# A change to a kernel

A Trainium2 kernel in Tile. Each change is traced through the code before it is run; then its result is given, and at the end why.

## The inputs

From the reference program:

~~~python
D_MODEL = 1024
BATCH = 1
SEQ = 512
DEPTH = 1
GM_W = 512
GM_GROUPS = 4
GM_CHUNK = 128
ML_H = 4
ML_DH = 128
ML_W = ML_H * ML_DH
ML_CHUNK = 64
CONV_K = 4
NSA_H = 8
NSA_G = 2
NSA_R = NSA_H // NSA_G
NSA_DH = 64
NSA_W = NSA_H * NSA_DH
NSA_KV = NSA_G * NSA_DH
NSA_NB = 3
CMP_BLOCK = 32
CMP_STRIDE = 16
SEL_BLOCK = 64
TOP_N = 8
WINDOW = 512
NSA_QC = 32
N_BRANCH = 3
D_FF = 4 * D_MODEL
EPS = 1e-6
NEG = -1e30
BIG = 1e4
F32 = jnp.float32
SPLIT_SIZES = (GM_W, GM_W, ML_W, ML_W, ML_W, ML_W, ML_H, ML_H, NSA_W, NSA_KV, NSA_KV, NSA_KV, NSA_KV, NSA_KV, NSA_KV, NSA_H * NSA_NB, D_MODEL, D_MODEL, D_MODEL)
P_TOTAL = sum(SPLIT_SIZES)
kernel_name = 'hybrid_gmlp_mlstm_nsa_block'
_first_inputs = setup_inputs
_narrow_inputs = setup_inputs
~~~

The reference program's inputs, by name, type and shape:

~~~text
x: float32 [1, 512, 1024]
c: float32 [1, 1024]
g_norm1: float32 [1, 1024]
g_norm2: float32 [1, 1024]
w_ada: float32 [1, 1024, 6144]
b_ada: float32 [1, 6144]
w_in: float32 [1, 1024, 7456]
gm_ln_g: float32 [1, 512]
gm_ln_b: float32 [1, 512]
gm_ws: float32 [1, 4, 128, 128]
gm_bs: float32 [1, 4, 128]
ml_conv_w: float32 [1, 4, 1024]
ml_conv_b: float32 [1, 1024]
ml_gate_b: float32 [1, 8]
ml_norm_g: float32 [1, 512]
nsa_pe_k: float32 [1, 32, 64]
nsa_pe_v: float32 [1, 32, 64]
nsa_phi_k1: float32 [1, 2048, 64]
nsa_phi_k2: float32 [1, 64, 64]
nsa_phi_v1: float32 [1, 2048, 64]
nsa_phi_v2: float32 [1, 64, 64]
w_up_a: float32 [1, 512, 1024]
w_up_b: float32 [1, 512, 1024]
w_up_c: float32 [1, 512, 1024]
w_out: float32 [1, 1024, 1024]
w_mlp1: float32 [1, 1024, 4096]
w_mlp2: float32 [1, 4096, 1024]
g_final: float32 [1024]
~~~

## The kernel

This version passes the check below. Parts that the changes do not touch are left out, as marked.

~~~python
from contextlib import ExitStack
import concourse.bass as bass
import concourse.tile as tile
from concourse import mybir
from concourse.masks import make_identity
from concourse._compat import with_exitstack
F32 = mybir.dt.float32
F32R = mybir.dt.float32r
AF = mybir.ActivationFunctionType
ALU = mybir.AluOpType
AX = mybir.AxisListType
P = 128
S = 512
D = 1024
KD = D // P
NT = S // P
FF = 4096
NF = FF // P
EPS = 1e-6
NEG = -1e33
GELU_C = 0.7978845608028654
GELU_A = 0.044715
ML_SCALE = 128.0 ** -0.5
SPLIT_SB = (0,1,2,3)
SLOPES = [2.0 ** (-(h + 1)) for h in range(8)]
V_C, V_G1, V_G2, V_SH1, V_SC1, V_SH2, V_SC2, V_CB, V_CW, V_PEK, V_PEV, V_LNG, V_LNB, V_NG, V_N = (
    0, 8, 16, 24, 32, 40, 48, 56, 64, 96, 128, 160, 164, 168, 172)
R_GB, R_BS = 0, 8
ZT_NKC, ZT_NVC, ZT_GU, ZT_MQK, ZT_SIG = 0, 1, 2, 6, 14
def boff(tb):
    return tb * (tb + 1) // 2 * P
def doff(sb):
    return [0, 512, 896, 1152][sb]
@with_exitstack
def trunk_kernel(ctx: ExitStack, tc: tile.TileContext, x, vecs, rows, late_rows, ada1, w_ada,
                 w_early, w_zt, w_tok, w_small, phi1, phi2, ws_t, w_up, w_out, w_m1, w_m2, out):
    nc = tc.nc
    V, A, G, T = nc.vector, nc.scalar, nc.gpsimd, nc.tensor
    const = ctx.enter_context(tc.tile_pool(name="const", bufs=1))
    stream = ctx.enter_context(tc.tile_pool(name="stream", bufs=2))
    small = ctx.enter_context(tc.tile_pool(name="small", bufs=2))
    psum = ctx.enter_context(tc.tile_pool(name="psum", bufs=2, space=bass.MemoryType.PSUM))
    work = ctx.enter_context(tc.tile_pool(name="work", bufs=1))
    nsa_scope, first_scope, win_scope, gm_scope, ml_scope = [ExitStack() for _ in range(5)]
    nsa = nsa_scope.enter_context(tc.tile_pool(name="nsa", bufs=1, reuse_waits="tile"))
    first = first_scope.enter_context(tc.tile_pool(name="first", bufs=1, reuse_waits="tile"))
    SLOTS = {"h": 16, "yc": 8, "kv": 20, "mr": 8}
    def page(tag, name, dt=F32, width=S):
        t = work.tile([P, 520 if tag == "kv" else S], dt, name=name, tag=tag, bufs=SLOTS[tag])
        return t[:, :width]
    def temp(pool, name, tag, bufs, dt=F32, width=S):
        return pool.tile([P, width], dt, name=name, tag=tag, bufs=bufs)
    def bank(tag, name):
        return psum.tile([P, 512], F32, name=name, tag=tag)
    def f(ap):
        return ap.bitcast(F32)
    def split(hi, lo, src, scale=None):
        if scale is None:
            A.copy(hi, src)
            V.tensor_tensor(lo, src, f(hi), op=ALU.subtract)
        else:
            A.activation(hi, src, AF.Copy, scale=scale)
            V.scalar_tensor_tensor(lo, src, scale, f(hi), op0=ALU.mult, op1=ALU.subtract)
    def load(src, cols):
        raw = stream.tile([P, D], F32, name="w_raw", tag="raw", bufs=3)
        nc.sync.dma_start(raw[:, :cols], src)
        return raw[:, :cols]
    def chunk(src, cols=D, pool_lo=False):
        raw = load(src, cols)
        hi = stream.tile([P, D], F32R, name="w_hi", tag="hi")[:, :cols]
        lo = stream.tile([P, D], F32R, name="w_lo", tag="lo")[:, :cols]
        A.copy(hi, raw)
        (G if pool_lo else V).tensor_tensor(lo, raw, f(hi), op=ALU.subtract)
        return hi, lo
    def mm3(ps, ah, al, bh, bl, first, last):
        T.matmul(ps, ah, bh, start=first, stop=False)
        T.matmul(ps, ah, bl, start=False, stop=False)
        T.matmul(ps, al, bh, start=False, stop=last)
    def rstd_of(ss, n, name, scale=1.0 / D):
        r = small.tile([P, n], F32, name=name)
        V.tensor_scalar(r, ss, scale, EPS, op0=ALU.mult, op1=ALU.add)
        G.tensor_tensor(r, r, mhalf[:, 0:r.shape[1]], op=ALU.pow)
        return r
    def tsl(tb):
        return slice(tb * P, (tb + 1) * P)
    vec = const.tile([P, V_N], F32, name="vec")
    nc.sync.dma_start(vec, vecs)
    xt = []
    for tb in range(NT):
        pr = []
        for hf in range(2):
# ... lines 92 to 95 left out
    ident = const.tile([P, P], F32, name="ident")
    make_identity(nc, ident)
    mhalf = const.tile([P, 16], F32, name="mhalf")
    G.memset(mhalf, -0.5)
    ones = const.tile([P, P], F32, name="ones")
    V.memset(ones, 1.0)
    cond = const.tile([P, KD], F32, name="cond")
    cth = small.tile([P, KD], F32, name="cth")
    A.activation(cth, vec[:, V_C:V_C + 8], AF.Tanh, scale=0.5)
    V.scalar_tensor_tensor(cth, cth, 1.0, vec[:, V_C:V_C + 8], op0=ALU.add, op1=ALU.mult)
    V.tensor_scalar(cond, cth, 0.5, None, op0=ALU.mult)
    bsc1 = nsa.tile([P, 8], F32, name="bsc1")
    V.tensor_scalar(bsc1, vec[:, V_SC1:V_SC1 + 8], 1.0, None, op0=ALU.add)
    ss1 = small.tile([P, NT, 2], F32, name="ss1")
    xT = [first.tile([P, 4, S], F32, name=f"xT{hf}") for hf in range(2)]
    for tb in range(NT):
        for hf in range(2):
# ... lines 113 to 125 left out
    ssum = small.tile([P, NT], F32, name="ssum")
    V.tensor_tensor(ssum, ss1[:, :, 0], ss1[:, :, 1], op=ALU.add)
    r1 = rstd_of(ssum, NT, "r1")
    rb = first.tile([P, S], F32, name="rb")
    dg = first.tile([P, S], F32, name="dg")
    for tb in range(NT):
        V.tensor_scalar(dg[:, tsl(tb)], ident, r1[:, tb:tb + 1], None, op0=ALU.mult)
    hh, hl = [], []
# ... lines 134 to 145 left out
        acc = temp(first, "ada_acc", "acc", 2, width=D)
        prod = [acc[:, i * 256:(i + 1) * 256] for i in (1, 2, 3)]
        acc = acc[:, 0:256]
# ... lines 149 to 155 left out
        G.tensor_tensor(prod[0], prod[0], prod[1], op=ALU.add)
        G.tensor_tensor(prod[0], prod[0], prod[2], op=ALU.add)
        V.tensor_tensor(acc, acc, prod[0], op=ALU.add)
        accs_[j] = [(acc, ones[:, 0:1])]
    def early_h(j):
        tp = bank("T", "ada_T")
# ... lines 162 to 170 left out
        ab = small.tile([P, 2], F32, name="ab")
# ... lines 172 to 176 left out
        A.activation(hi, h, AF.Identity, bias=ab[:, 1:2])
# ... lines 178 to 180 left out
    with tc.manual_schedule(engines={mybir.EngineType.PE}):
# ... lines 182 to 194 left out
    master = nsa.tile([P, 512], F32, name="master")
    G.iota(master, pattern=[[1, 512]], base=-384, channel_multiplier=-1, allow_small_or_imprecise_dtypes=True)
    G.affine_select(out=master, in_=master, pattern=[[-1, 512]], compare_op=ALU.is_ge, fill=NEG, base=384,
                    channel_multiplier=1)
    cmaster = nsa.tile([P, NT, 32], F32, name="cmaster")
    G.iota(cmaster, pattern=[[-128, NT], [16, 32]], base=0, channel_multiplier=-1,
           allow_small_or_imprecise_dtypes=True)
    G.tensor_scalar(cmaster, cmaster, 15.5, None, op0=ALU.add)
    G.affine_select(out=cmaster, in_=cmaster, pattern=[[128, NT], [-16, 32]], compare_op=ALU.is_ge, fill=NEG,
                    base=-31, channel_multiplier=1)
    flag = const.tile([P, 1], F32, name="flag")
    G.memset(flag, 1.0)
    G.affine_select(out=flag, in_=flag, pattern=[[0, 1]], compare_op=ALU.is_ge, fill=0.0, base=-31,
                    channel_multiplier=1)
    dmask = const.tile([P, P], F32, name="dmask")
    G.memset(dmask, 0.0)
    G.affine_select(out=dmask, in_=dmask, pattern=[[1, P]], compare_op=ALU.is_ge, fill=-NEG, base=0,
                    channel_multiplier=-1)
    p2 = nsa.tile([64, 192], F32, name="p2")
    nc.sync.dma_start(p2, phi2)
    gb = nsa.tile([P, 8], F32, name="gb")
    nc.sync.dma_start(gb, rows[R_GB:R_GB + 8].partition_broadcast(P))
    def zt(n, pool_lo=False):
        wh, wl = chunk(w_zt[n], D, pool_lo)
        ps = bank("mm", "zt")
        for k in range(KD):
            mm3(ps, wh[:, tsl(k)], wl[:, tsl(k)], hh[k], hl[k], k == 0, k == KD - 1)
        return ps
    def ztok(n, evac, pool_lo=True):
        ps = [bank("mm", "ztok") for _ in range(2)]
        for c in range(2):
            wh, wl = chunk(w_tok[n * 2 + c], D, pool_lo)
            for tb in range(NT):
                o = ps[tb // 2][:, (tb % 2) * 256:(tb % 2) * 256 + 256]
                for kk in range(4):
                    k = 4 * c + kk
                    ws_ = slice(kk * 256, (kk + 1) * 256)
                    T.matmul(o, hh[k][:, tsl(tb)], wh[:, ws_], start=k == 0 and tb % 2 == 0, stop=False)
                    T.matmul(o, hl[k][:, tsl(tb)], wh[:, ws_], start=False, stop=False)
                    T.matmul(o, hh[k][:, tsl(tb)], wl[:, ws_], start=False, stop=k == KD - 1 and tb % 2 == 1)
            if c == 0:
                yield 1
        for tb in range(NT):
            evac(tb, ps[tb // 2][:, (tb % 2) * 256:(tb % 2) * 256 + 256])
        yield 1
    Q2 = [page("kv", f"q2_{h}", F32R) for h in range(8)]
    Khh, Kll = {}, {}
    def evac_q(h):
        ps = early[h // 2]
        r = (h % 2) * 64
        o = 64 - r
        A.activation(Q2[h][r:r + 64, :], ps[r:r + 64, :], AF.Copy, scale=0.125)
        V.scalar_tensor_tensor(Q2[h][o:o + 64, :], ps[r:r + 64, :], 0.125, f(Q2[h][r:r + 64, :]), op0=ALU.mult,
                               op1=ALU.subtract)
    def evac_k(br, g):
        ps = early[4 + br]
        Khh[br, g] = page("kv", "khh", F32R)
        Kll[br, g] = page("kv", "kll", F32R)
        r = g * 64
        o = 64 - r
        A.copy(Khh[br, g][r:r + 64, :], ps[r:r + 64, :])
        A.copy(Khh[br, g][o:o + 64, :], ps[r:r + 64, :])
        V.tensor_tensor(Kll[br, g][r:r + 64, :], ps[r:r + 64, :], f(Khh[br, g][r:r + 64, :]), op=ALU.subtract)
        V.tensor_copy(Kll[br, g][o:o + 64, :], f(Kll[br, g][r:r + 64, :]))
    for h in range(8):
        evac_q(h)
    for br in range(2):
        for g in range(2):
            evac_k(br, g)
    vc = []
    kch = nsa.tile([P, 64], F32R, name="kch")
    kcl = nsa.tile([P, 64], F32R, name="kcl")
    wins = {}
    first_scope.close()
    cw = win_scope.enter_context(tc.tile_pool(name="cw", bufs=1, reuse_waits="tile"))
    def windows(n, ps, pe):
        w = temp(cw, "win", "win", 2, width=D).rearrange("p (m g c) -> p m g c", m=16, g=2)
        G.memset(w[:, :, :, 31:32], 0.0)
        for g in range(2):
# ... lines 274 to 282 left out
    def halves(name, src, eng):
        t = temp(cw, name, name, 2, F32R, width=2 * D).rearrange("p (m s c) -> p m s c", m=16, s=2)
        A.copy(t[:, :, 0, :], src)
        eng.tensor_tensor(t[:, :, 1, :], src, f(t[:, :, 0, :]), op=ALU.subtract)
        return t
# ... lines 288 to 290 left out
    def compress(n):
        hp = bank("S", "hid")
        for m in range(16):
            T.matmul(hp[:, :128], phis[n][:, m].rearrange("p s c -> p (s c)"),
                     wins[n][:, m].rearrange("p s c -> p (s c)"), start=m == 0, stop=m == 15)
        hs = small.tile([64, 64], F32, name="c_hid")
        t1 = small.tile([64, 64], F32, name="c_t1")
        A.copy(t1, hp[64:128, :64])
        V.tensor_tensor(t1, t1, hp[:64, 64:128], op=ALU.add)
        V.tensor_tensor(hs, t1, hp[:64, :64], op=ALU.add)
        V.tensor_tensor(t1, hs, hs, op=ALU.mult)
        V.tensor_scalar(t1, t1, GELU_A, 1.0, op0=ALU.mult, op1=ALU.add)
        V.tensor_tensor(t1, t1, hs, op=ALU.mult)
        A.activation(t1, t1, AF.Tanh, scale=GELU_C)
        V.scalar_tensor_tensor(t1, t1, 1.0, hs, op0=ALU.add, op1=ALU.mult)
        V.tensor_scalar(hs, t1, 0.5, None, op0=ALU.mult)
        if n == 0:
            kp = bank("S", "kcmp")
            T.matmul(kp[:, :64], p2[:, 0:128], hs, start=True, stop=True)
            split(kch, kcl, kp[:, :64])
            return
        for g in range(2):
            hr = small.tile([64, 4, 32], F32, name="c_rep")
            V.tensor_copy(hr, hs[:, g * 32:(g + 1) * 32].unsqueeze(1).to_broadcast([64, 4, 32]))
            vp = bank("S", "vcmp")
            T.matmul(vp[:, :64], hr.rearrange("e r c -> e (r c)"), p2[:, 128:192], start=True, stop=True)
            vv = nsa.tile([P, 128], F32R, name=f"vc{g}")
            split(vv[:, 0:64], vv[:, 64:128], vp[:, :64])
            vc.append(vv)
    windows(0, zt(ZT_NKC, pool_lo=True), V_PEK)
    windows(1, zt(ZT_NVC, pool_lo=True), V_PEV)
    V2 = [page("kv", f"v2_{tb}", F32R).rearrange("p (b g e) -> p b g e", b=2, g=2) for tb in range(NT)]
    V32 = [nsa.tile([P, 2, 2, 128], F32, name=f"v32_{tb}") for tb in range(NT)]
    mg = const.tile([P, NT, 8], F32, name="mg")
    gate = const.tile([P, NT, 24], F32, name="gate")
    gv3 = gate.rearrange("p t (h b) -> p t h b", b=3)
    sm = [bank(t, "sm") for t in ("mm", "mm", "acc", "acc")]
    for c, (k0, k1) in enumerate(((0, 3), (3, 6), (6, 8))):
        wh, wl = chunk(w_small[:, k0 * 288:k1 * 288], (k1 - k0) * 288, pool_lo=True)
        for tb in range(NT):
            for k in range(k0, k1):
                ws_ = slice((k - k0) * 288, (k - k0 + 1) * 288)
                T.matmul(sm[tb][:, :288], hh[k][:, tsl(tb)], wh[:, ws_], start=k == 0, stop=False)
                T.matmul(sm[tb][:, :288], hl[k][:, tsl(tb)], wh[:, ws_], start=False, stop=False)
                T.matmul(sm[tb][:, :288], hh[k][:, tsl(tb)], wl[:, ws_], start=False, stop=k == KD - 1)
    for tb in range(NT):
        src = sm[tb][:, 0:256].rearrange("p (b g e) -> p b g e", b=2, g=2)
        V.tensor_copy(V32[tb][:, :, :, 0:64], src)
        G.memset(V32[tb][:, :, :, 64:128], 0.0)
        split(V2[tb][:, :, :, 0:64], V2[tb][:, :, :, 64:128], V32[tb][:, :, :, 0:64])
        V.tensor_tensor(mg[:, tb, :], sm[tb][:, 256:264], gb, op=ALU.add)
        A.activation(gate[:, tb, :], sm[tb][:, 264:288], AF.Tanh, scale=0.5)
    V.tensor_scalar(gate, gate, 1.0, 0.5, op0=ALU.add, op1=ALU.mult)
    V.tensor_scalar(gv3[:, 0, :, 0], gv3[:, 0, :, 0], flag, None, op0=ALU.mult)
    compress(0)
    compress(1)
    win_scope.close()
    att = nsa_scope.enter_context(tc.tile_pool(name="att", bufs=1, reuse_waits="tile"))
    ych = [None] * 4
    ycl = [None] * 4
    pc = {}
    def cmp_scores(g):
        cb = temp(nsa, "cbias", "cb", 1)
        for r in range(4):
            V.tensor_scalar(cb.rearrange("p (t r c) -> p t r c", t=4, r=4)[:, :, r, :], cmaster,
                            SLOPES[g * 4 + r], None, op0=ALU.mult)
        sp = bank("S", "cS")
        for r in range(4):
            for tb in range(NT):
                o = (tb * 4 + r) * 32
                q = Q2[g * 4 + r][:, tsl(tb)]
                T.matmul(sp[:, o:o + 32], q, kch[:, g * 32:(g + 1) * 32], start=True, stop=False)
                T.matmul(sp[:, o:o + 32], q, kcl[:, g * 32:(g + 1) * 32], start=False, stop=True)
        cs = cb
        V.tensor_tensor(cs, sp, cb, op=ALU.add)
        c3 = cs.rearrange("p (n c) -> p n c", c=32)
        cm = small.tile([P, 16], F32, name="cmx")
        V.tensor_reduce(cm, c3, axis=AX.X, op=ALU.max)
        V.tensor_tensor(c3, c3, cm.unsqueeze(2).to_broadcast([P, 16, 32]), op=ALU.subtract)
        A.activation(cs, cs, AF.Exp)
        V.tensor_reduce(cm, c3, axis=AX.X, op=ALU.add)
        V.reciprocal(cm, cm)
        cg = small.tile([P, 16], F32, name="cgate")
        V.tensor_tensor(cg.rearrange("p (t r) -> p t r", t=4), cm.rearrange("p (t r) -> p t r", t=4),
                        gv3[:, :, g * 4:(g + 1) * 4, 0], op=ALU.mult)
        V.tensor_tensor(c3, c3, cg.unsqueeze(2).to_broadcast([P, 16, 32]), op=ALU.mult)
        tp = bank("T", "cT")
        for tb in range(NT):
            T.transpose(tp[:, tsl(tb)], cs[:, tsl(tb)], ident)
        pch, pcl = temp(att, "pch", "pc", 2, F32R), temp(att, "pcl", "pc", 2, F32R)
        split(pch, pcl, tp)
        pc[g] = (pch, pcl)
    bias_of = {}
    accs = {}
    yraw = {}
    def weights(h, br):
        g = h // 4
        if br == 0:
            bias_of[h] = temp(att, "bias", "bias", 2)
            G.tensor_scalar(bias_of[h], master, SLOPES[h], None, op0=ALU.mult)
        bias = bias_of[h]
        sb_ = temp(att, "scores", "sb", 3, width=1280)
        mx = small.tile([P, NT], F32, name="mx", bufs=3)
        sums = small.tile([P, NT], F32, name="sums", bufs=3)
        for tb in range(NT):
            n = (tb + 1) * P
            sp = bank("S", "S")
            q = Q2[h][:, tsl(tb)]
            T.matmul(sp[:, :n], q, Khh[br, g][:, :n], start=True, stop=False)
            T.matmul(sp[:, :n], q, Kll[br, g][:, :n], start=False, stop=True)
            V.tensor_tensor_reduce(out=sb_[:, boff(tb):boff(tb) + n], in0=sp[:, :n], in1=bias[:, 512 - n:],
                                   scale=1.0, scalar=-3e38, op0=ALU.add, op1=ALU.max, accum_out=mx[:, tb:tb + 1])
        V.tensor_scalar(mx, mx, -1.0, None, op0=ALU.mult)
        for tb in range(NT):
            b = sb_[:, boff(tb):boff(tb) + (tb + 1) * P]
            A.activation(b, b, AF.Exp, bias=mx[:, tb:tb + 1], accum_out=sums[:, tb:tb + 1])
        V.reciprocal(sums, sums)
        V.tensor_tensor(sums, sums, gv3[:, :, h, br + 1], op=ALU.mult)
        for tb in range(NT):
            n = (tb + 1) * P
            b = sb_[:, boff(tb):boff(tb) + n]
            if tb % 2 == 0:
                G.tensor_tensor(b, b, sums[:, tb:tb + 1].to_broadcast([P, n]), op=ALU.mult)
            else:
                V.tensor_scalar(b, b, sums[:, tb:tb + 1], None, op0=ALU.mult)
        return sb_
    def values(h, br, sb_):
        g, r = divmod(h, 4)
        pr = slice(r * 32, r * 32 + 32)
        if br == 0:
            accs[h] = bank("acc", "pv")
            T.matmul(accs[h], vc[g][pr, :], pc[g][0][pr, :], start=True, stop=False)
            T.matmul(accs[h], vc[g][pr, :], pc[g][1][pr, :], start=False, stop=False)
        acc = accs[h]
        for sb in range(NT):
            c0 = sb * P
            tp = bank("T", "pT")
            for tb in range(sb, NT):
                T.transpose(tp[:, tsl(tb)], sb_[:, boff(tb) + c0:boff(tb) + c0 + P], ident)
            last = br == 1 and sb == NT - 1
            if sb in SPLIT_SB:
                ph, pl = temp(att, "pt_hi", "pt", 8, F32R), temp(att, "pt_lo", "pt", 8, F32R)
                split(ph[:, c0:], pl[:, c0:], tp[:, c0:])
                vv = V2[sb][:, br, g, :]
                T.matmul(acc[:, c0:], vv, ph[:, c0:], start=False, stop=False)
                T.matmul(acc[:, c0:], vv, pl[:, c0:], start=False, stop=last)
            else:
                pt = temp(att, "pt", "pt", 8)
                A.copy(pt[:, c0:], tp[:, c0:])
                T.matmul(acc[:, c0:], V32[sb][:, br, g, :], pt[:, c0:], start=False, stop=last)
        if br == 0:
            return
        i = h // 2
        if h % 2 == 0:
            yraw[i] = [temp(att, "y_c", "y_c", 2) for _ in range(2)]
        for part, y in enumerate(yraw[i]):
            A.copy(y[(h % 2) * 64:(h % 2) * 64 + 64, :], acc[part * 64:part * 64 + 64, :])
        if h % 2 == 1:
            y, y2 = yraw[i]
            G.tensor_tensor(y, y, y2, op=ALU.add)
            ych[i], ycl[i] = page("yc", "yc_hi", F32R), page("yc", "yc_lo", F32R)
            A.copy(ych[i], y)
            G.tensor_tensor(ycl[i], y, f(ych[i]), op=ALU.subtract)
    gvr = [None] * 4
    gur = [None] * 4
    yah = [None] * 4
    yal = [None] * 4
    def evac_gv(half):
        def ev(tb, ps):
            if half == 0:
                gvr[tb] = page("mr", "gv")
            A.copy(gvr[tb][:, half * 256:half * 256 + 256], ps)
        return ev
    def gelu2(ts):
        tmp = [temp(gm, "g_tmp", "tmp", 6) for _ in ts]
        for t, u in zip(ts, tmp):
            A.activation(u, t, AF.Square)
        for t, u in zip(ts, tmp):
            V.tensor_scalar(u, u, GELU_A, 1.0, op0=ALU.mult, op1=ALU.add)
        for t, u in zip(ts, tmp):
            V.tensor_tensor(u, u, t, op=ALU.mult)
            A.activation(u, u, AF.Tanh, scale=GELU_C)
        for t, u in zip(ts, tmp):
            V.scalar_tensor_tensor(t, u, 1.0, t, op0=ALU.add, op1=ALU.mult)
    def gmlp():
        gelu2(gvr)
        yield
        gelu2(gur)
        yield
        st = small.tile([P, NT, 2], F32, name="gst")
        for tb in range(NT):
            s6 = small.tile([P, 6], F32, name="g_s6", bufs=4)
            V.bn_stats(s6, gvr[tb])
            V.bn_aggr(st[:, tb, :], s6)
        rs = rstd_of(st[:, :, 1], NT, "g_rs", scale=0.25)
        V.tensor_scalar(rs, rs, 0.5, None, op0=ALU.mult)
        yield
        vh, vl = [], []
        for tb in range(NT):
            V.tensor_scalar(gvr[tb], gvr[tb], st[:, tb, 0:1], rs[:, tb:tb + 1], op0=ALU.subtract, op1=ALU.mult)
            vh.append(page("kv", "gv_hi", F32R))
            vl.append(page("kv", "gv_lo", F32R))
            split(vh[tb], vl[tb], gvr[tb])
        yield
        for g in range(4):
            gs = tsl(g)
            ps = bank("S", "mix")
            for c in range(NT):
                mm3(ps[:, tsl(c)], vh[c][:, gs], vl[c][:, gs], wsh[:, gs], wsl[:, gs], True, True)
            y = temp(gm, "y_a", "tmp", 6)
            V.scalar_tensor_tensor(y.rearrange("p (c t) -> p c t", c=4), ps.rearrange("p (c t) -> p c t", c=4),
                                   vec[:, V_LNG + g:V_LNG + g + 1],
                                   bsr[:, gs].unsqueeze(1).to_broadcast([P, 4, P]), op0=ALU.mult, op1=ALU.add)
            V.tensor_tensor(y, y, gur[g], op=ALU.mult)
            yah[g], yal[g] = page("mr", "ya_hi", F32R), page("mr", "ya_lo", F32R)
            split(yah[g], yal[g], y, scale=0.5)
            yield
    bias_t = const.tile([P, 10, 4], F32, name="d_bias")
    em = const.tile([P, NT, 4], F32, name="em")
    mprow = const.tile([4, S], F32, name="mprow")
    def mlstm_gates():
        lf, e, u, w = [small.tile([P, NT, 4], F32, name=f"lf{i}", bufs=1) for i in range(4)]
        fg = mg[:, :, 4:8]
        V.tensor_scalar(e, fg, -1.0, None, op0=ALU.mult)
        V.tensor_tensor(e, e, fg, op=ALU.min)
        A.activation(e, e, AF.Exp)
        V.tensor_scalar(u, e, 1.0, None, op0=ALU.add)
        V.tensor_scalar(w, u, -1.0, None, op0=ALU.add)
        V.tensor_tensor(w, e, w, op=ALU.subtract)
        V.reciprocal(lf, u)
        V.tensor_tensor(w, w, lf, op=ALU.mult)
        A.activation(u, u, AF.Ln)
        V.tensor_tensor(u, u, w, op=ALU.add)
        V.scalar_tensor_tensor(lf, fg, 0.0, u, op0=ALU.min, op1=ALU.subtract)
        def row(name):
            return temp(gm, name, "row", 4)[:4, :]
        lfr, ir, br = row("lfr"), row("ir"), row("br")
        for dst, src in ((lfr, lf), (ir, mg)):
            tp = bank("T", "gT")
            for tb in range(NT):
                T.transpose(tp[:4, tsl(tb)], src[:, tb, 0:4], ident)
            V.tensor_copy(dst, tp[:4, :])
        for tb in range(NT):
            V.tensor_tensor_scan(br[:, tsl(tb)], ones[:4, :], lfr[:, tsl(tb)], 0.0, ALU.mult, ALU.add)
        mr = row("mr")
        V.tensor_tensor_scan(mr, lfr, ir, 0.0, ALU.add, ALU.max)
        V.tensor_tensor(mprow, mr, br, op=ALU.subtract)
        yield
        tq = bank("T", "gT2")
        for tb in range(NT):
            T.transpose(tq[:, 40 + tb * 4:44 + tb * 4], mr[:, tsl(tb)], ident[:4, :4])
        cur = ir
        n = 0
        V.tensor_tensor(cur, ir, br, op=ALU.subtract)
        for dl in range(NT):
            if dl:
                w4 = (NT - dl) * P
                V.tensor_tensor(cur[:, :w4].rearrange("h (b t) -> h b t", t=P),
                                cur[:, :w4].rearrange("h (b t) -> h b t", t=P),
                                br.rearrange("h (b t) -> h b t", t=P)[:, dl - 1:NT - 1, P - 1:P].to_broadcast(
                                    [4, NT - dl, P]), op=ALU.add)
            for sb in range(NT - dl):
                T.transpose(tq[:, n * 4:n * 4 + 4], cur[:, tsl(sb)], ident[:4, :4])
                n += 1
        V.tensor_copy(bias_t.rearrange("p n h -> p (n h)"), tq[:, :40])
        A.activation(em.rearrange("p t h -> p (t h)"), tq[:, 40:56], AF.Exp, scale=-1.0)
        yield
# ... lines 558 to 561 left out
    den = const.tile([P, NT, 4], F32, name="den")
    qk = {}
    ready = set()
    def evac_mv(half):
        def ev(tb, ps):
            if half == 0:
                mvh[tb] = page("kv", "mv_hi", F32R, 520).rearrange("p (h e) -> p h e", h=4)
                mvl[tb] = page("kv", "mv_lo", F32R)
            hs = slice(2 * half, 2 * half + 2)
            split(mvh[tb][:, hs, 0:128], mvl[tb][:, half * 256:half * 256 + 256].rearrange("p (h e) -> p h e", h=2),
                  ps.rearrange("p (h e) -> p h e", h=2))
            A.copy(mvh[tb][:, hs, 128:130], onez[:, 0:2].unsqueeze(1).to_broadcast([P, 2, 2]))
        return ev
    def evac_og(half):
        def ev(tb, ps):
            if half == 0:
                og[tb] = temp(post, "og", "og", 4)
            o = og[tb][:, half * 256:half * 256 + 256]
            A.activation(o, ps, AF.Tanh, scale=0.5)
        return ev
# ... lines 582 to 584 left out
        A.activation(y, ps, AF.Identity, scale=cw(3), bias=vec[:, V_CB + i:V_CB + i + 1])
# ... lines 586 to 588 left out
        A.activation(th, y, AF.Tanh, scale=0.5)
        V.scalar_tensor_tensor(y, th, 1.0, y, op0=ALU.add, op1=ALU.mult)
# ... lines 591 to 603 left out
        for sb in range(NT):
# ... lines 605 to 609 left out
        ph, pl = temp(ml_, "p_hi", "p_hi", 2, F32R, width=1280), temp(ml_, "p_lo", "p_lo", 2, F32R, width=1280)
        (qh, ql), (kh, kl) = qk[h], qk[4 + h]
        for sb in range(NT):
# ... lines 613 to 640 left out
    mst = const.tile([P, NT, 4, 2], F32, name="m_st")
    def head_stats(h):
        for tb in range(NT):
            s6 = small.tile([P, 6], F32, name="m_s6", bufs=4)
            V.bn_stats(s6, nums[tb][:, tsl(h)])
            V.bn_aggr(mst[:, tb, h, :], s6)
    def chain(*gens):
        for g_ in gens:
            yield from g_
    def mlstm_out():
        r = small.tile([P, NT, 4], F32, name="m_r", bufs=1)
        v = small.tile([P, NT, 4], F32, name="m_v", bufs=1)
        V.tensor_scalar(r, den, -1.0, None, op0=ALU.mult)
        V.tensor_tensor(r, r, den, op=ALU.max)
        V.tensor_tensor(r, r, em, op=ALU.max)
        V.reciprocal(r, r)
        V.tensor_tensor(v, mst[:, :, :, 1], r, op=ALU.mult)
        V.tensor_tensor(v, v, r, op=ALU.mult)
        V.tensor_scalar(v, v, EPS, None, op0=ALU.add)
        G.tensor_tensor(v.rearrange("p t h -> p (t h)"), v.rearrange("p t h -> p (t h)"), mhalf, op=ALU.pow)
        V.tensor_tensor(r, r, v, op=ALU.mult)
        yield
        for tb in range(NT):
# ... lines 664 to 678 left out
    mh, ml = [None] * 8, [None] * 8
    def merge(b, yh, yl, pool_lo=True):
        for jp in range(4):
            sig = []
            for u in range(2):
                ps = zt(ZT_SIG + b * 8 + 2 * jp + u, pool_lo)
                s_ = temp(post, "sig", "sig", 2)
                A.activation(s_, ps, AF.Tanh, scale=0.5)
                sig.append(s_)
                yield 1
            wh, wl = chunk(w_up[b][jp], D, pool_lo)
            for u in range(2):
                j = 2 * jp + u
                ps = bank("mm", "up")
                for k in range(4):
                    mm3(ps, wh[:, tsl(u * 4 + k)], wl[:, tsl(u * 4 + k)], yh[k], yl[k], k == 0, k == 3)
                if macc[j] is None:
                    macc[j] = temp(post, "merged", "m", 8)
                    V.scalar_tensor_tensor(macc[j], sig[u], 1.0, ps, op0=ALU.add, op1=ALU.mult)
                else:
                    V.scalar_tensor_tensor(sig[u], sig[u], 1.0, ps, op0=ALU.add, op1=ALU.mult)
                    V.tensor_tensor(macc[j], macc[j], sig[u], op=ALU.add)
                if b == 1:
                    t_ = "yc" if j < 4 else "mr"
                    mh[j], ml[j] = page(t_, "merged_hi", F32R), page(t_, "merged_lo", F32R)
                    split(mh[j], ml[j], macc[j], scale=0.5)
            yield 1
    def fill_gmlp():
        for hf in range(2):
            yield from ztok(hf, evac_gv(hf))
        for g in range(4):
            ps = zt(ZT_GU + g, True)
            gur[g] = page("mr", "gu")
            A.copy(gur[g], ps)
            yield 1
    def fill_mv():
        for half in range(2):
            yield from ztok(2 + half, evac_mv(half))
    def fill_og():
        for half in range(2):
            yield from ztok(4 + half, evac_og(half))
    def run(gen, n=1):
        for _ in range(n):
            next(gen, None)
    fill = fill_gmlp()
    steps = [(h, br) for h in range(8) for br in range(2)]
    pend = None
    for n, (h, br) in enumerate(steps):
        if n % 8 == 0:
            cmp_scores(h // 4)
        sb_ = weights(h, br)
        if n % 2 == 0:
            run(fill)
        if pend is not None:
            values(*pend)
        pend = (h, br, sb_)
    values(*pend)
    nsa_scope.close()
    post = ctx.enter_context(tc.tile_pool(name="post", bufs=1, reuse_waits="tile"))
    gm = gm_scope.enter_context(tc.tile_pool(name="gm", bufs=1, reuse_waits="tile"))
    onez = const.tile([P, 2], F32, name="onez")
    G.memset(onez[:, 0:1], 1.0)
    G.memset(onez[:, 1:2], 0.0)
    ngh = const.tile([P, 4], F32, name="ngh")
    V.tensor_scalar(ngh, vec[:, V_NG:V_NG + 4], 0.5, None, op0=ALU.mult)
    bsr = gm.tile([P, 512], F32, name="bsr")
# ... lines 745 to 747 left out
    G.affine_select(out=wst.rearrange("p (g t) -> p g t", g=4), in_=wst.rearrange("p (g t) -> p g t", g=4),
                    pattern=[[0, 4], [1, P]], compare_op=ALU.is_ge, fill=0.0, base=0, channel_multiplier=-1)
    wsh = gm.tile([P, 512], F32R, name="wsh")
    wsl = gm.tile([P, 512], F32R, name="wsl")
    wp = bank("T", "ws_sum")
    T.matmul(wp, ones, wst, start=True, stop=True)
    for g in range(4):
        V.scalar_tensor_tensor(bsr[:, tsl(g)], wp[:, tsl(g)], vec[:, V_LNB + g:V_LNB + g + 1], bsr[:, tsl(g)],
                               op0=ALU.mult, op1=ALU.add)
    split(wsh, wsl, wst)
    side = chain(mlstm_gates(), gmlp())
    mv = fill_mv()
    mc = merge(2, ych, ycl)
    for n in range(4):
        run(mv)
        run(side)
    for _ in side:
        run(mc)
    gm_scope.close()
    ml_ = ml_scope.enter_context(tc.tile_pool(name="ml", bufs=1, reuse_waits="tile"))
    ma = merge(0, yah, yal)
    both = chain(mc, ma)
    for h in range(4):
        for i in (h, 4 + h):
            ps = zt(ZT_MQK + i, True)
            run(both)
            conv(i, ps)
        head_weights(h)
        run(both)
        if h:
            head_values(h - 1)
            head_stats(h - 1)
        run(both)
    og_ = fill_og()
    run(og_, 2)
    head_values(3)
    head_stats(3)
    run(og_, 2)
    for _ in mlstm_out():
        run(both)
    for _ in both:
        pass
    ml_scope.close()
    late = ctx.enter_context(tc.tile_pool(name="late", bufs=1, reuse_waits="tile"))
    def ada_acc(piece):
        acc = [late.tile([P, S], F32, name="ada2", tag="ada2", bufs=2) for _ in range(2)]
        for k in range(KD):
            raw = late.tile([P, D], F32, name="ada_raw", tag="araw", bufs=2)
# ... lines 796 to 805 left out
    def ada_cols(piece, dst, add):
        for acc in ada_acc(piece):
            if acc is None:
                yield
        tp = bank("T", "ada_c")
        for j in range(8):
            T.matmul(tp[:, 2 * j:2 * j + 2], acc[j // 4][:, tsl(j % 4)], ones[:, 0:2], start=True, stop=True)
        V.tensor_tensor(dst, tp[:, 0:16:2], add, op=ALU.add)
        yield
    gts_ = {}
    def ada_bcast(piece, row):
        for acc in ada_acc(piece):
# ... lines 818 to 820 left out
        for hf in range(2):
            r = late.tile([P, S], F32, name="gt", tag="gt", bufs=2)
# ... lines 823 to 829 left out
    ab2 = const.tile([P, 2, 8], F32, name="ab2")
    def modulation():
        yield from ada_bcast(2, 0)
        yield from ada_cols(3, ab2[:, 1, :], vec[:, V_SH2:V_SH2 + 8])
        yield from ada_cols(4, ab2[:, 0, :], vec[:, V_SC2:V_SC2 + 8])
        V.scalar_tensor_tensor(ab2[:, 0, :], ab2[:, 0, :], 1.0, vec[:, V_G2:V_G2 + 8], op0=ALU.add, op1=ALU.mult)
    mod = modulation()
    for _ in merge(1, ybh, ybl):
        run(mod, 2)
    for _ in mod:
        pass
    x1 = [[page("h", "x1") for _ in range(2)] for _ in range(NT)]
    for tb in range(NT):
        for hf in range(2):
            nc.sync.dma_start(x1[tb][hf], x[tsl(tb), hf * 512:(hf + 1) * 512])
    def lm(name, dt):
        return temp(post, name, "m", 8, dt)
    def lw(name, dt):
        return temp(late, name, "w", 8, dt)
    def lkv(name, dt):
        return page("kv", name, dt)
    def tok_gemm(chunks, ah, al, finish, tags, held=None):
        ps = [bank(t, "tok") for t in tags]
        n = len(chunks)
        nh = len(held) // 4 if held else 0
        def step(tb, k, wh, wl):
            T.matmul(ps[tb], ah[k][:, tsl(tb)], wh, start=k == 0, stop=False)
            T.matmul(ps[tb], al[k][:, tsl(tb)], wh, start=False, stop=False)
            T.matmul(ps[tb], ah[k][:, tsl(tb)], wl, start=False, stop=k == 2 * n - 1)
# ... lines 859 to 871 left out
        for tb in range(NT):
# ... lines 873 to 875 left out
    def add_out(hf, gt, ss=None, then=None):
        def fin(tb, ps):
            t = temp(post, "o_tmp", "sig", 2)
            V.tensor_tensor(t, ps, gt[hf], op=ALU.mult)
            V.tensor_tensor(x1[tb][hf], x1[tb][hf], t, op=ALU.add)
            if ss is not None:
                A.activation(t, x1[tb][hf], AF.Square, accum_out=ss[:, tb, hf:hf + 1])
            if then is not None:
                then(tb)
        return fin
    ss2 = small.tile([P, NT, 2], F32, name="ss2")
    hh2 = [page("kv", "h2_hi", F32R) for _ in range(KD)]
    hl2 = [page("kv", "h2_lo", F32R) for _ in range(KD)]
    def rstd_block(ss, tb, name):
        s_ = small.tile([P, 1], F32, name=name + "s", bufs=4)
        V.tensor_tensor(s_, ss[:, tb, 0:1], ss[:, tb, 1:2], op=ALU.add)
        r = small.tile([P, 1], F32, name=name, bufs=4)
        V.tensor_scalar(r, s_, 1.0 / D, EPS, op0=ALU.mult, op1=ALU.add)
        G.tensor_tensor(r, r, mhalf[:, 0:r.shape[1]], op=ALU.pow)
        return r
    def norm2(tb):
        r = rstd_block(ss2, tb, "r2")
        for hf in range(2):
# ... lines 899 to 912 left out
    ss3 = small.tile([P, NT, 2], F32, name="ss3")
    gfin = [page("h", "gfin") for _ in range(2)]
    for hf in range(2):
        nc.sync.dma_start(gfin[hf], late_rows[2 * D + hf * 512:2 * D + (hf + 1) * 512].partition_broadcast(P))
    mod = ada_bcast(5, 1)
    def final(tb):
        r = rstd_block(ss3, tb, "r3")
        for hf in range(2):
            V.scalar_tensor_tensor(x1[tb][hf], x1[tb][hf], r, gfin[hf], op0=ALU.mult, op1=ALU.mult)
            nc.sync.dma_start(out[tsl(tb), hf * 512:(hf + 1) * 512], x1[tb][hf])
# ... lines 923 to 939 left out
        for hf in range(2):
# ... lines 941 to 949 left out
    def cols(v):
        return v.reshape(-1, P).T
    def tiles_t(w):
        k, n = w.shape
        return w.reshape(k // P, P, n // P, P).transpose(2, 1, 0, 3).reshape(n // P, P, k)
    def tiles_k(w):
        k, n = w.shape
        return w.reshape(k // 256, 2, P, n // 512, 512).transpose(3, 0, 2, 1, 4).reshape(-1, P, 1024)
# ... lines 958 to 969 left out
    at = 0
# ... lines 971 to 976 left out
    w_zt = tiles_t(np.concatenate([o["nkc"], o["nvc"], o["gu"], o["mq"], o["mk"], o["ga"], o["gb"], o["gc"]], axis=1))
    w_tok = np.concatenate([o["gv"], o["mv"], o["mo"]], axis=1)
    w_tok = w_tok.reshape(2, 4, P, 6, 256).transpose(3, 0, 2, 1, 4).reshape(12, P, D)
# ... lines 980 to 994 left out
def kernel(**inputs):
# ... lines 996 to 1001 left out
    for name, a in packed.items():
        a = np.ascontiguousarray(a)
        arrays[f"in_{name}"] = a
        args.append(nc.dram_tensor(f"in_{name}", a.shape, mybir.dt.from_np(a.dtype), kind="ExternalInput").ap())
    args.append(nc.dram_tensor("out_0", (S, D), F32, kind="ExternalOutput").ap())
# ... lines 1007 to 1011 left out
~~~

## The check

Each version is built for the chip and then run in the instruction-level simulator with its race detector on. The run must end, and the outputs must be finite and agree with the reference within bounds. A version can fail by a data race, a semaphore race, a deadlock, NaN or inf, wrong values, a read of memory that it has not written, or a refusal by the build. The simulator fills memory that was never written with NaN and refuses most reads of bytes that still belong to an earlier tile. Tile gives a tile its slot at its first write; tiles of one tag take their slots in the order in which the code first writes them, while other ready work may be reordered; a deadlock over slots is found when the kernel is built. The race detector takes semaphore waits and drains, with what follows from them, as order. Queue order serves between TensorE's matmuls and transposes, except in the row-tile case below; on another engine it does not order a compute instruction's write after an earlier compute instruction's read, whatever the distance. It also counts as data races, when nothing orders them, two engines on one PSUM bank and 32-partition quadrant, reads included; two matmuls from different row tiles of one tiling mode into one bank and quadrant; and two Pool instructions in which different Q7 cores both read or both write the same 16 partitions, the cores being counted from each operand's start partition. A wait on an engine's compute instruction covers its earlier compute instructions. Most reads of SBUF or PSUM bytes last written under another tensor's name are refused, padding included.

## Change 1, to the kernel above

~~~diff
--- before.py
+++ after.py
@@ -21,6 +21,8 @@
 GELU_C = 0.7978845608028654
 GELU_A = 0.044715
 ML_SCALE = 128.0 ** -0.5
+SB_BUFS = 3
+PRE_FILL = 16
 SPLIT_SB = (0,1,2,3)
 SLOPES = [2.0 ** (-(h + 1)) for h in range(8)]
 V_C, V_G1, V_G2, V_SH1, V_SC1, V_SH2, V_SC2, V_CB, V_CW, V_PEK, V_PEV, V_LNG, V_LNB, V_NG, V_N = (
@@ -237,8 +239,14 @@
         for tb in range(NT):
             evac(tb, ps[tb // 2][:, (tb % 2) * 256:(tb % 2) * 256 + 256])
         yield 1
-    Q2 = [page("kv", f"q2_{h}", F32R) for h in range(8)]
+    Q2 = {}
     Khh, Kll = {}, {}
+    for g in range(2):
+        for h in range(4 * g, 4 * g + 4):
+            Q2[h] = page("kv", f"q2_{h}", F32R)
+        for br in range(2):
+            Khh[br, g] = page("kv", "khh", F32R)
+            Kll[br, g] = page("kv", "kll", F32R)
     def evac_q(h):
         ps = early[h // 2]
         r = (h % 2) * 64
@@ -248,8 +256,6 @@
                                op1=ALU.subtract)
     def evac_k(br, g):
         ps = early[4 + br]
-        Khh[br, g] = page("kv", "khh", F32R)
-        Kll[br, g] = page("kv", "kll", F32R)
         r = g * 64
         o = 64 - r
         A.copy(Khh[br, g][r:r + 64, :], ps[r:r + 64, :])
@@ -342,17 +348,13 @@
         A.activation(gate[:, tb, :], sm[tb][:, 264:288], AF.Tanh, scale=0.5)
     V.tensor_scalar(gate, gate, 1.0, 0.5, op0=ALU.add, op1=ALU.mult)
     V.tensor_scalar(gv3[:, 0, :, 0], gv3[:, 0, :, 0], flag, None, op0=ALU.mult)
-    compress(0)
-    compress(1)
-    win_scope.close()
-    att = nsa_scope.enter_context(tc.tile_pool(name="att", bufs=1, reuse_waits="tile"))
     ych = [None] * 4
     ycl = [None] * 4
     pc = {}
     def cmp_scores(g):
         cb = temp(nsa, "cbias", "cb", 1)
         for r in range(4):
-            V.tensor_scalar(cb.rearrange("p (t r c) -> p t r c", t=4, r=4)[:, :, r, :], cmaster,
+            G.tensor_scalar(cb.rearrange("p (t r c) -> p t r c", t=4, r=4)[:, :, r, :], cmaster,
                             SLOPES[g * 4 + r], None, op0=ALU.mult)
         sp = bank("S", "cS")
         for r in range(4):
@@ -363,82 +365,91 @@
                 T.matmul(sp[:, o:o + 32], q, kcl[:, g * 32:(g + 1) * 32], start=False, stop=True)
         cs = cb
         V.tensor_tensor(cs, sp, cb, op=ALU.add)
+        yield
         c3 = cs.rearrange("p (n c) -> p n c", c=32)
         cm = small.tile([P, 16], F32, name="cmx")
         V.tensor_reduce(cm, c3, axis=AX.X, op=ALU.max)
         V.tensor_tensor(c3, c3, cm.unsqueeze(2).to_broadcast([P, 16, 32]), op=ALU.subtract)
+        yield
         A.activation(cs, cs, AF.Exp)
+        yield
         V.tensor_reduce(cm, c3, axis=AX.X, op=ALU.add)
         V.reciprocal(cm, cm)
         cg = small.tile([P, 16], F32, name="cgate")
         V.tensor_tensor(cg.rearrange("p (t r) -> p t r", t=4), cm.rearrange("p (t r) -> p t r", t=4),
                         gv3[:, :, g * 4:(g + 1) * 4, 0], op=ALU.mult)
         V.tensor_tensor(c3, c3, cg.unsqueeze(2).to_broadcast([P, 16, 32]), op=ALU.mult)
+        yield
         tp = bank("T", "cT")
         for tb in range(NT):
             T.transpose(tp[:, tsl(tb)], cs[:, tsl(tb)], ident)
         pch, pcl = temp(att, "pch", "pc", 2, F32R), temp(att, "pcl", "pc", 2, F32R)
         split(pch, pcl, tp)
         pc[g] = (pch, pcl)
-    bias_of = {}
-    accs = {}
-    yraw = {}
-    def weights(h, br):
-        g = h // 4
-        if br == 0:
-            bias_of[h] = temp(att, "bias", "bias", 2)
-            G.tensor_scalar(bias_of[h], master, SLOPES[h], None, op0=ALU.mult)
-        bias = bias_of[h]
-        sb_ = temp(att, "scores", "sb", 3, width=1280)
-        mx = small.tile([P, NT], F32, name="mx", bufs=3)
-        sums = small.tile([P, NT], F32, name="sums", bufs=3)
-        for tb in range(NT):
-            n = (tb + 1) * P
-            sp = bank("S", "S")
-            q = Q2[h][:, tsl(tb)]
-            T.matmul(sp[:, :n], q, Khh[br, g][:, :n], start=True, stop=False)
-            T.matmul(sp[:, :n], q, Kll[br, g][:, :n], start=False, stop=True)
-            V.tensor_tensor_reduce(out=sb_[:, boff(tb):boff(tb) + n], in0=sp[:, :n], in1=bias[:, 512 - n:],
-                                   scale=1.0, scalar=-3e38, op0=ALU.add, op1=ALU.max, accum_out=mx[:, tb:tb + 1])
-        V.tensor_scalar(mx, mx, -1.0, None, op0=ALU.mult)
-        for tb in range(NT):
+        yield
+    bias_of, accs, yraw, step_ = {}, {}, {}, {}
+    def scores(n, tb):
+        h, br = divmod(n, 2)
+        if tb == 0:
+            if br == 0:
+                bias_of[h] = temp(att, "bias", "bias", 2)
+                G.tensor_scalar(bias_of[h], master, SLOPES[h], None, op0=ALU.mult)
+            mx = small.tile([P, NT], F32, name="mx", bufs=3)
+            sums = small.tile([P, NT], F32, name="sums", bufs=3)
+            step_[n] = (temp(att, "scores", "sb", SB_BUFS, width=1280), mx, sums)
+        sb_, mx, _ = step_[n]
+        n_ = (tb + 1) * P
+        sp = bank("S", "S")
+        q = Q2[h][:, tsl(tb)]
+        T.matmul(sp[:, :n_], q, Khh[br, h // 4][:, :n_], start=True, stop=False)
+        T.matmul(sp[:, :n_], q, Kll[br, h // 4][:, :n_], start=False, stop=True)
+        V.tensor_tensor_reduce(out=sb_[:, boff(tb):boff(tb) + n_], in0=sp[:, :n_], in1=bias_of[h][:, 512 - n_:],
+                               scale=1.0, scalar=-3e38, op0=ALU.add, op1=ALU.max, accum_out=mx[:, tb:tb + 1])
+        if tb == NT - 1:
+            V.tensor_scalar(mx, mx, -1.0, None, op0=ALU.mult)
+    def exps(n, tb):
+        sb_, mx, sums = step_[n]
+        b = sb_[:, boff(tb):boff(tb) + (tb + 1) * P]
+        A.activation(b, b, AF.Exp, bias=mx[:, tb:tb + 1], accum_out=sums[:, tb:tb + 1])
+    def scale(n, t0, t1):
+        h, br = divmod(n, 2)
+        sb_, _, sums = step_[n]
+        V.reciprocal(sums[:, t0:t1], sums[:, t0:t1])
+        V.tensor_tensor(sums[:, t0:t1], sums[:, t0:t1], gv3[:, t0:t1, h, br + 1], op=ALU.mult)
+        for tb in range(t0, t1):
             b = sb_[:, boff(tb):boff(tb) + (tb + 1) * P]
-            A.activation(b, b, AF.Exp, bias=mx[:, tb:tb + 1], accum_out=sums[:, tb:tb + 1])
-        V.reciprocal(sums, sums)
-        V.tensor_tensor(sums, sums, gv3[:, :, h, br + 1], op=ALU.mult)
-        for tb in range(NT):
-            n = (tb + 1) * P
-            b = sb_[:, boff(tb):boff(tb) + n]
-            if tb % 2 == 0:
-                G.tensor_tensor(b, b, sums[:, tb:tb + 1].to_broadcast([P, n]), op=ALU.mult)
-            else:
-                V.tensor_scalar(b, b, sums[:, tb:tb + 1], None, op0=ALU.mult)
-        return sb_
-    def values(h, br, sb_):
+            V.tensor_scalar(b, b, sums[:, tb:tb + 1], None, op0=ALU.mult)
+    pts_ = {}
+    def turn(n, sb):
+        sb_ = step_[n][0]
+        c0 = sb * P
+        tp = bank("T", "pT")
+        for tb in range(sb, NT):
+            T.transpose(tp[:, tsl(tb)], sb_[:, boff(tb) + c0:boff(tb) + c0 + P], ident)
+        if sb in SPLIT_SB:
+            ph, pl = temp(att, "pt_hi", "pt", 8, F32R), temp(att, "pt_lo", "pt", 8, F32R)
+            split(ph[:, c0:], pl[:, c0:], tp[:, c0:])
+            pts_[n, sb] = (ph, pl)
+        else:
+            pt = temp(att, "pt", "pt", 8)
+            A.copy(pt[:, c0:], tp[:, c0:])
+            pts_[n, sb] = (pt,)
+    def apply(n, sb):
+        h, br = divmod(n, 2)
         g, r = divmod(h, 4)
-        pr = slice(r * 32, r * 32 + 32)
-        if br == 0:
+        if br == 0 and sb == 0:
+            pr = slice(r * 32, r * 32 + 32)
             accs[h] = bank("acc", "pv")
             T.matmul(accs[h], vc[g][pr, :], pc[g][0][pr, :], start=True, stop=False)
             T.matmul(accs[h], vc[g][pr, :], pc[g][1][pr, :], start=False, stop=False)
         acc = accs[h]
-        for sb in range(NT):
-            c0 = sb * P
-            tp = bank("T", "pT")
-            for tb in range(sb, NT):
-                T.transpose(tp[:, tsl(tb)], sb_[:, boff(tb) + c0:boff(tb) + c0 + P], ident)
-            last = br == 1 and sb == NT - 1
-            if sb in SPLIT_SB:
-                ph, pl = temp(att, "pt_hi", "pt", 8, F32R), temp(att, "pt_lo", "pt", 8, F32R)
-                split(ph[:, c0:], pl[:, c0:], tp[:, c0:])
-                vv = V2[sb][:, br, g, :]
-                T.matmul(acc[:, c0:], vv, ph[:, c0:], start=False, stop=False)
-                T.matmul(acc[:, c0:], vv, pl[:, c0:], start=False, stop=last)
-            else:
-                pt = temp(att, "pt", "pt", 8)
-                A.copy(pt[:, c0:], tp[:, c0:])
-                T.matmul(acc[:, c0:], V32[sb][:, br, g, :], pt[:, c0:], start=False, stop=last)
-        if br == 0:
+        c0 = sb * P
+        last = br == 1 and sb == NT - 1
+        t = pts_.pop((n, sb))
+        vv = (V2 if len(t) == 2 else V32)[sb][:, br, g, :]
+        for p_ in t:
+            T.matmul(acc[:, c0:], vv, p_[:, c0:], start=False, stop=last and p_ is t[-1])
+        if not last:
             return
         i = h // 2
         if h % 2 == 0:
@@ -449,7 +460,7 @@
             y, y2 = yraw[i]
             G.tensor_tensor(y, y, y2, op=ALU.add)
             ych[i], ycl[i] = page("yc", "yc_hi", F32R), page("yc", "yc_lo", F32R)
-            A.copy(ych[i], y)
+            G.tensor_copy(ych[i], y)
             G.tensor_tensor(ycl[i], y, f(ych[i]), op=ALU.subtract)
     gvr = [None] * 4
     gur = [None] * 4
@@ -703,42 +714,97 @@
                     mh[j], ml[j] = page(t_, "merged_hi", F32R), page(t_, "merged_lo", F32R)
                     split(mh[j], ml[j], macc[j], scale=0.5)
             yield 1
-    def fill_gmlp():
-        for hf in range(2):
-            yield from ztok(hf, evac_gv(hf))
-        for g in range(4):
-            ps = zt(ZT_GU + g, True)
-            gur[g] = page("mr", "gu")
-            A.copy(gur[g], ps)
-            yield 1
-    def fill_mv():
-        for half in range(2):
-            yield from ztok(2 + half, evac_mv(half))
+    def early_fill():
+        units = [("t", 0), ("t", 1), ("t", 2), ("t", 3)] + [("z", g) for g in range(4)] + [
+            ("t", 4), ("t", 5), ("t", 6), ("t", 7)]
+        def prep(u):
+            return chunk(w_tok[u[1]] if u[0] == "t" else w_zt[ZT_GU + u[1]], D, True)
+        nxt = prep(units[0])
+        for m, (kind, i) in enumerate(units):
+            wh, wl = nxt
+            if m + 1 < len(units):
+                nxt = prep(units[m + 1])
+            if kind == "z":
+                ps = bank("mm", "zt")
+                for k in range(KD):
+                    mm3(ps, wh[:, tsl(k)], wl[:, tsl(k)], hh[k], hl[k], k == 0, k == KD - 1)
+                    if k < KD - 1:
+                        yield
+                gur[i] = page("mr", "gu")
+                A.copy(gur[i], ps)
+                yield
+                continue
+            n, c = divmod(i, 2)
+            if c == 0:
+                ps = [bank("mm", "ztok") for _ in range(2)]
+            for tb in range(NT):
+                o = ps[tb // 2][:, (tb % 2) * 256:(tb % 2) * 256 + 256]
+                for kk in range(4):
+                    k = 4 * c + kk
+                    ws_ = slice(kk * 256, (kk + 1) * 256)
+                    T.matmul(o, hh[k][:, tsl(tb)], wh[:, ws_], start=k == 0 and tb % 2 == 0, stop=False)
+                    T.matmul(o, hl[k][:, tsl(tb)], wh[:, ws_], start=False, stop=False)
+                    T.matmul(o, hh[k][:, tsl(tb)], wl[:, ws_], start=False, stop=k == KD - 1 and tb % 2 == 1)
+                    if kk == 1 or (kk == 3 and (c == 0 or tb % 2 == 0)):
+                        yield
+                if c == 1 and tb % 2 == 1:
+                    ev = (evac_gv(0), evac_gv(1), evac_mv(0), evac_mv(1))[n]
+                    for t_ in (tb - 1, tb):
+                        ev(t_, ps[t_ // 2][:, (t_ % 2) * 256:(t_ % 2) * 256 + 256])
+                    yield
     def fill_og():
         for half in range(2):
             yield from ztok(4 + half, evac_og(half))
     def run(gen, n=1):
         for _ in range(n):
             next(gen, None)
-    fill = fill_gmlp()
-    steps = [(h, br) for h in range(8) for br in range(2)]
-    pend = None
-    for n, (h, br) in enumerate(steps):
-        if n % 8 == 0:
-            cmp_scores(h // 4)
-        sb_ = weights(h, br)
-        if n % 2 == 0:
-            run(fill)
-        if pend is not None:
-            values(*pend)
-        pend = (h, br, sb_)
-    values(*pend)
+    onez = const.tile([P, 2], F32, name="onez")
+    G.memset(onez[:, 0:1], 1.0)
+    G.memset(onez[:, 1:2], 0.0)
+    fill = early_fill()
+    compress(0)
+    run(fill, PRE_FILL // 2)
+    compress(1)
+    run(fill, PRE_FILL - PRE_FILL // 2)
+    win_scope.close()
+    att = nsa_scope.enter_context(tc.tile_pool(name="att", bufs=1, reuse_waits="tile"))
+    for _ in cmp_scores(0):
+        pass
+    NS = 16
+    cmp1 = cmp_scores(1)
+    left = 96 - PRE_FILL
+    E_ = mybir.EngineType
+    with tc.manual_schedule(engines={E_.PE, E_.Activation, E_.DVE}):
+        done = 0
+        for n in range(NS + 2):
+            for i in range(4):
+                if n < NS:
+                    scores(n, i)
+                if 1 <= n <= NS:
+                    if i < 3:
+                        for tb in ((0, 1), (2,), (3,))[i]:
+                            exps(n - 1, tb)
+                k = (n * 4 + i + 1) * left // (4 * (NS + 2))
+                if n >= 2 and i > 0:
+                    turn(n - 2, i)
+                run(fill, k - done)
+                done = k
+                if n >= 2 and i == 0:
+                    turn(n - 2, i)
+                if n >= 3 and i == 0:
+                    apply(n - 3, 3)
+                if n >= 2 and i > 0:
+                    apply(n - 2, i - 1)
+                if 1 <= n <= NS and i >= 2:
+                    scale(n - 1, 2 * i - 4, 2 * i - 2)
+                if n in (6, 7):
+                    run(cmp1)
+        apply(NS - 1, 3)
+        for _ in fill:
+            pass
     nsa_scope.close()
     post = ctx.enter_context(tc.tile_pool(name="post", bufs=1, reuse_waits="tile"))
     gm = gm_scope.enter_context(tc.tile_pool(name="gm", bufs=1, reuse_waits="tile"))
-    onez = const.tile([P, 2], F32, name="onez")
-    G.memset(onez[:, 0:1], 1.0)
-    G.memset(onez[:, 1:2], 0.0)
     ngh = const.tile([P, 4], F32, name="ngh")
     V.tensor_scalar(ngh, vec[:, V_NG:V_NG + 4], 0.5, None, op0=ALU.mult)
     bsr = gm.tile([P, 512], F32, name="bsr")
@@ -756,11 +822,7 @@
                                op0=ALU.mult, op1=ALU.add)
     split(wsh, wsl, wst)
     side = chain(mlstm_gates(), gmlp())
-    mv = fill_mv()
     mc = merge(2, ych, ycl)
-    for n in range(4):
-        run(mv)
-        run(side)
     for _ in side:
         run(mc)
     gm_scope.close()
~~~

### Trace

1. The diff, hunk by hunk.
   - Constants: `SB_BUFS = 3` and `PRE_FILL = 16`.
   - `Q2`, `Khh`, `Kll`: `page("kv")` calls grouped by g, those of `Khh` and `Kll` taken out of `evac_k`. Still 16 tiles.
   - `compress(0)`, `compress(1)`, `win_scope.close()` and the `att` pool move down to the driver.
   - `cmp_scores` becomes a generator; its bias products go from V to G. Touches tag `cb` (1 slot), banks `S` and `T`, and tag `pc` (2 slots).
   - `weights` and `values` are split into `scores`, `exps`, `scale`, `turn`, `apply`. Touches tags `sb` (3), `pt` (8), `bias` (2), `mx`/`sums` (3), banks `S`, `T`, `acc`.
   - `A.copy(ych[i], y)` becomes `G.tensor_copy`.
   - `early_fill` replaces `fill_gmlp` and `fill_mv`. Touches tags `raw`, `hi`, `lo`, bank `mm`, pages `mr` and `kv`.
   - `onez` moves up. The new driver sits in `manual_schedule` over PE, Activation and DVE.
   - The `mv` loop is removed.

2. The `kv` pages. A tile gets its slot at first write, so the moved calls alone alter no slot; `evac_q` and then `evac_k` still write first. The count is 8 Q2 + 8 K + 4 V2 = 20, the size of the tag. Each `evac_q`/`evac_k` writes both partition halves of its tile before any matmul reads it. Closed.

3. Does `early_fill` yield 96 times, as `left = 96 - PRE_FILL` assumes? A c=0 unit yields at kk=1 and kk=3 for four tb: 8. A c=1 unit yields four times at kk=1, twice at kk=3 (even tb) and twice after evacuation: 8. A "z" unit yields 7 + 1 = 8. Twelve units give 96. The final `for _ in fill` also runs the generator out.

4. Weight slots of the fill. Trip m calls `prep(units[m + 1])` before its own matmuls, so two `hi` and two `lo` tiles are live. `prep(m + 1)` takes the slot of unit m-1, whose matmuls were all written earlier. In bank `mm`, a "t" pair holds both banks for two units and evacuates before the next request. Closed.

5. When do the `mv` pages claim `kv` slots? The first evacuation is in unit index 9 on its fourth advance, advance 76 overall, so advance 60 inside the loop. `k = (n*4+i+1)*80//72` reaches 60 at n=13, i=1. Heads 0 to 3 are last read by `scores(7, 3)` at n=7, so 4 Q2 + 4 K = 8 slots are freed, which is what four `mvh` and four `mvl` need. `onez` is filled before `fill` starts. Closed, with slots taken from the free pool.

6. The steady pipeline at n=5:
   - `scores(5, 0)` takes the `sb` slot of step 2, whose last reader is `turn(2, 3)` at n=4, i=3: already written.
   - `exps(4, 0)` needs the negated `mx` of step 4, made by `scores(4, 3)` at n=4.
   - `scale(4, 0, 2)` at i=2 follows the exps of tb 0 and 1 at i=0. `scale(4, 2, 4)` at i=3 follows tb 2 (i=1) and tb 3 (i=2).
   - `turn(3, sb)` follows both scales of step 3 at n=4.
   - `pt`: each turn takes two of 8 tiles and `apply` frees them one i later, so about four are live.
   
   No backward wait in this part.

7. Legality of the moved operands. `G.tensor_scalar` reads `cmaster` and writes `cb`, both SBUF. `G.tensor_copy(ych[i], y)` is SBUF to SBUF. The Trainium skill (PSUM page) bars GpSimd from PSUM, so neither is refused on that ground. `cb` has one slot: the second `cmp_scores` writes it at n=6, long after the first generator was run to its end by `for _ in cmp_scores(0)`. Closed.

8. The order of `cmp1`. `run(cmp1)` stands inside the i loop, so it runs at (6,0), (6,1), (6,2), (6,3), (7,0) and on. Its segments are:
   - (6,0): scores and bias add.
   - (6,1): max and subtract.
   - (6,2): `A.activation(cs, cs, AF.Exp)`.
   - (6,3): sum, reciprocal, gate product.
   - (7,0): transposes, then `pch, pcl = temp(att, "pch", "pc", 2, F32R), temp(att, "pcl", "pc", 2, F32R)` and `split(pch, pcl, tp)`.
   
   The remaining three runs do at most nothing. `pc[1]` is set well before `apply(8, 0)` at n=10, so the data arrives in time.

9. Are the two `pc` slots free at (7,0)? `pc[0]` fills both: `pch` and `pcl` share the tag, with bufs 2. Its readers are `apply(n, 0)` with br=0 and h in 0..3, that is n = 0, 2, 4, 6:
   - `apply(4, 0)` is written at n=6, i=1, before.
   - `apply(6, 0)` has h, br = divmod(6, 2) = (3, 0) and g, r = divmod(3, 4) = (0, 3), so it executes `T.matmul(accs[h], vc[g][pr, :], pc[g][0][pr, :], ...)` on `pc[0]`. By `apply(n - 2, i - 1)` it is written at n=8, i=1.
   
   The new `pch` therefore asks for its slot while a reader of the old one is still to come in the code.

10. Can another order rescue it? The region is `tc.manual_schedule(engines={E_.PE, E_.Activation, E_.DVE})`, and the call's purpose is to keep those engines in written order. `split` begins with `A.copy(hi, src)` on Activation, at (7,0). It must wait for the PE matmuls of `apply(6, 0)`.
   - Those stand behind `turn(6, 0)` at (8,0) on PE. `apply(6, 0)` also reads `pts_[6, 0]`, whose `A.copy` stands later on Activation than the blocked copy.
   - `turn(6, 0)` reads scores whose `exps(6, ...)` are issued at n=7, again on Activation: `exps(6, 0)` at (7,0) precedes the `run(cmp1)`, but `exps(6, 2)` and `exps(6, 3)` at i=1 and i=2 come after the blocked copy.
   
   The cycle is: copy into `pch` waits for `apply(6, 0)`; that waits for `A.copy` in `turn(6, 0)`; that waits in Activation order for the copy into `pch`.

11. Is the old kernel free of this? There `cmp_scores(1)` was called at n=8, and `values` of step 6 had been written at n=7, since `pend` lags by one. The last `pc[0]` reader was thus already written. The new pipeline lags by two steps and one i, and the new call is a step earlier, so the margin became negative.

12. Remaining places, briefly. `accs` uses two `acc` banks; at n=4, i=1 `apply(2, 0)` opens head 1 while head 0's last apply was at n=4, i=0, so it fits. `y_c`'s two tiles are refilled after the G adds of the previous pair. `compress` runs before `win_scope.close()`, so its windows are alive. SBUF tags keep their counts, and `onez` adds 8 bytes per partition earlier in an existing pool. The left-out lines for `conv` and `head_weights` come after the blocked point.

13. Weighing. The `pc` slot cycle is independent of timing and is met while the build allocates slots, before any simulated value exists. No refusal by space or operand rule was found ahead of it. The forecast is a deadlock over the two slots of tag `pc`, found at build time.

Verdict before the run: it deadlocks (chance of passing: 4 in 100).

### Result

The version deadlocked.

~~~text
DeadlockException: Deadlock detected!
Tile x1_5687 (needed by I-5695, InstDMACopy from kernel.py::906) is waiting for a slot of tag 'h' of pool 'work' (bufs=16); all of that tag's slots are held by h_hi_234, h_hi_278, h_hi_334, h_hi_390, h_hi_446, h_hi_502, h_hi_558, h_hi_614, h_lo_235, h_lo_279, h_lo_335, h_lo_391, h_lo_447, h_lo_503, h_lo_559, h_lo_615.
Tile w_raw_2479 (needed by I-2480, InstDMACopy from kernel.py::68) is waiting for a slot of tag 'raw' of pool 'stream' (bufs=3); all of that tag's slots are held by w_raw_1946, w_raw_2104, w_raw_2289.
Tile bias_2184 (needed by I-2185, InstTensorScalarPtr from kernel.py::396) is waiting for a slot of tag 'bias' (without tag= or offset=, a tile's tag is its name) of pool 'att' (bufs=2); all of that tag's slots are held by bias_1754, bias_1999.
Tile pch_1929 (needed by I-1931, InstTensorCopy from kernel.py::61) is waiting for a slot of tag 'pc' of pool 'att' (bufs=2); all of that tag's slots are held by pch_1242, pcl_1243.
Tile pT_1963 (needed by I-1964, InstMatmult from kernel.py::428) is waiting for a slot of tag 'T' of pool 'psum' (bufs=2); all of that tag's slots are held by cT_1924, pT_1938.
If the tiles on a line above must be live at the same time, raise bufs= for their tag or give some of them another tag.
  line 1069, in kernel: with tile.TileContext(nc, schedule_with_timeline_sim=True) as tc:
~~~

## Trying a fix

Steps 9 and 10 found this fault. `pch_1929` waits for tag `pc`, whose two slots `pch_1242` and `pcl_1243` are kept by the unwritten `apply(6, 0)`. The `T`, `bias`, `raw` and `h` lines follow from it. The repair must write `cmp1`'s split after that reader, at (8,1).

~~~diff
--- before.py
+++ after.py
@@ -798,5 +798,5 @@
                 if 1 <= n <= NS and i >= 2:
                     scale(n - 1, 2 * i - 4, 2 * i - 2)
-                if n in (6, 7):
+                if n in (8, 9):
                     run(cmp1)
         apply(NS - 1, 3)
~~~

The split now falls at (9,0), after `apply(6, 0)` at (8,1) and before `apply(8, 0)` at (10,1), which first reads `pc[1]`. Eight runs still exhaust the five segments, and no tile or byte is added. The `S` and `T` banks it takes are freed by work written earlier. The risk is a second fault hidden by the build deadlock, such as a space limit, a race, or a slot cycle in the left-out lines. Chance of passing: 83 in 100.

The patched version passed the check.

The run confirms that a `pc` write at (9,0) clears the deadlock and that the rest of the change passes the check; the patched version was not run on a chip. The patch cures the fault and keeps two slots, at the price of starting `cmp_scores(1)` two steps later. "The repair must write" is too strong: `bufs` 4 for `pch` and `pcl`, at `pch, pcl = temp(att, "pch", "pc", 2, F32R)`, is another place to mend.

## Why change 1 failed

The rule comes from the check's description and the message: tiles of one tag share `bufs` slots, and a new tile's first write waits while all of them are held, here for the last reader of the old one. In a region that keeps written order, that reader must not depend, directly or through other engines, on work queued behind the write; having the reader written first, for every tag, ensures this. Before the change, `cmp_scores(1)` was called at n=8, after `values` of step 6 at n=7, so the same two slots were enough.

On a chip. The build stops while the instructions are being ordered, so no program exists and nothing reaches a chip.

The trace in hindsight. The forecast was right. Steps 8 and 9 decided it, together with step 10 apart from one link.

One link in step 10 is false: "that waits for `A.copy` in `turn(6, 0)`". The two `pc[0]` matmuls come before those reading `pts_`, so they wait only in PE order, behind the transposes of `turn(6, 0)`, which need `exps(6, 2)` and `exps(6, 3)`. The message shows PE likely stopped earlier still, at `pT_1963`.

Step 11's "the new call is a step earlier" fits only the split at (7,0): the first run of `cmp1` is at (6,0), two steps before the old call at n=8.

The recounts hold: 96 yields, advance 60 at n=13, i=1, and 20 `kv` pages. The patched version's pass agrees with the trace on `kv`, `mm` and `acc`. Step 12 left `conv` and `head_weights` unread; step 10 assumed that the manual region keeps written order, as the deadlock bears out.

To carry over. When a software pipeline delays a tile's readers, or prefetches the next group in a fixed-order region, compare the code position of the next tile's first write with that of the old tile's last reader, tag by tag. If the write comes first and the reader depends, directly or through other engines, on work queued behind that write, move the write behind the reader or give the tag slots for both.
